# A change to a kernel

A Trainium2 kernel in raw Bass. Each change is traced through the code before it is run; then its result is given, and at the end why.

## The inputs

From the reference program:

~~~python
D_MODEL = 1024
BATCH = 1
SEQ = 256
DEPTH = 2
N_META = 16
BLOCK = 128
N_PAD = BLOCK - N_META
FOX_HEADS = 8
FOX_HEAD_DIM = D_MODEL // 16
FOX_WIDTH = FOX_HEADS * FOX_HEAD_DIM
GLA_HEADS = 4
GLA_WIDTH = D_MODEL // 2
GLA_DV = GLA_WIDTH // GLA_HEADS
GLA_DK = GLA_DV // 2
GLA_KWIDTH = GLA_HEADS * GLA_DK
GLA_GATE_RANK = 16
GLA_GATE_TEMP = 16.0
D_FF = ((8 * D_MODEL // 3 + 127) // 128) * 128
RMS_EPS = 1e-6
SPLIT_SIZES = (FOX_WIDTH, FOX_WIDTH, FOX_WIDTH, FOX_HEADS, GLA_KWIDTH, GLA_KWIDTH, GLA_WIDTH, GLA_GATE_RANK, GLA_WIDTH, D_MODEL, D_MODEL)
N_IN = 3 * FOX_WIDTH + FOX_HEADS + 2 * GLA_KWIDTH + 2 * GLA_WIDTH + GLA_GATE_RANK + 2 * D_MODEL
N_A_LAYERS = DEPTH // 2
N_B_LAYERS = DEPTH - N_A_LAYERS
MEM_TOKENS = 256
D_FF_2 = 2816
HEAD_DIM = 64
MEM_HEADS = 4
MEM_WIDTH = MEM_HEADS * HEAD_DIM
MLSTM_HEADS = 4
MLSTM_HEAD_DIM = 192
MLSTM_WIDTH = MLSTM_HEADS * MLSTM_HEAD_DIM
MLSTM_CHUNK = 128
CONV_WIDTH = 4
HEADS_PER_GROUP = 4
NUM_BUCKETS = 32
def setup_inputs(seed=0):
    out = dict(first_inputs(seed))
    for name, value in second_inputs(seed + 1).items():
        if name != "x":
            out[name + "_2"] = value
    return out
def setup_inputs(seed=0):
    import zlib
    import numpy as np
    out = dict(_drawn_inputs(seed))
    spreads = {}
    factors = {'g_gla_out': 2.799,
     'g_pre_ffn2': 3.656,
     'g_post_ffn2': 5.236,
     'ffn1_norm_2': 8.0,
     'ffn2_norm_2': 8.0,
     'mix_norm_2': 7.617,
     'mem_norm_2': 8.0,
     'mem_q_norm_2': 8.0,
     'mem_k_norm_2': 8.0,
     'a_h_norm_2': 41.966,
     'b_q_norm_2': 42.457,
     'kv_norm_2': 33.094,
     'kv_k_norm_2': 37.492,
     'rel_bias_2': 50.829}
    for name, (base, spread) in spreads.items():
        noise = np.random.default_rng([zlib.crc32(name.encode()), seed]).standard_normal(out[name].shape)
        drawn = base * np.exp(spread * noise) if base else spread * noise
        out[name] = __import__('jax').numpy.asarray(drawn.astype(out[name].dtype))
    for name, factor in factors.items():
        out[name] = (out[name] * factor).astype(out[name].dtype)
    return out
~~~

## The kernel

This version passes the check below. Parts that the changes do not touch are left out, as marked.

~~~python
import math
from contextlib import ExitStack
import numpy as np
import concourse.bass as bass
from concourse import mybir
F32 = mybir.dt.float32
F32R = mybir.dt.float32r
ALU = mybir.AluOpType
ACT = mybir.ActivationFunctionType
AX_X = mybir.AxisListType.X
P = 128
D = 1024
KD = D // P
SEQ = 256
N_META = 16
T1 = N_META + SEQ
DEPTH = 2
D_FF = 2816
NF = D_FF // P
EPS = 1e-6
NEG = -1e30
RING = 7
SLOT = 1024
LEAD = 4
HEAD = 4
TAIL = 3
FOX_HEADS, HD = 8, 64
FOX_W = FOX_HEADS * HD
GLA_HEADS, GLA_DK, GLA_DV = 4, 64, 128
GLA_KW, GLA_W, GATE_RANK = GLA_HEADS * GLA_DK, GLA_HEADS * GLA_DV, 16
SUB = 16
N_SUB = T1 // SUB
SPLIT = (FOX_W, FOX_W, FOX_W, FOX_HEADS, GLA_KW, GLA_KW, GLA_W, GATE_RANK, GLA_W, D, D)
SPLIT_AT = [sum(SPLIT[:i]) for i in range(len(SPLIT))]
ML_HEADS, ML_DK = 4, 192
ML_W = ML_HEADS * ML_DK
MH = ML_DK // 2
MEM_W = 256
DIL_GROUPS = ((128, 1), (512, 4), (2048, 16))
DIL_HEADS = 4
DIL_W = 3 * DIL_HEADS * HD
BUCKETS, MAX_DIST = 32, 2048
TOK_TILES1 = [(0, 128), (128, 128), (256, 16)]
TOK_TILES2 = [(0, 128), (128, 128)]
CONST_W = [("ident", 128), ("mean1024", 128), ("mean128", 128), ("mean64", 128), ("mean192", 128), ("ones", T1),
           ("causal", 384), ("causalT", 256), ("pickd", 2 * 80), ("rep", GLA_HEADS * 128), ("blocks", 4 * 128),
           ("sel", 4 * 128)]
CONST_AT = {}
# ... lines 49 to 52 left out
CONST_N = _at
# ... lines 54 to 65 left out
        for half in range(2):
# ... lines 67 to 92 left out
H_OF_POST = {("f", 0): 1, ("m", 0): 2, ("f", 1): 3, ("f", 2): 4, ("m", 1): 5, ("f", 3): 6}
FILLS = ["f0", "m0", "y0", "f1", "f2", "m1", "y1", "f3", "f4", "a", "f5", "kv", "f6", "b", "f7"]
FILL = {name: i for i, name in enumerate(FILLS)}
H_OF_FILL = dict(f0=0, m0=1, f1=2, f2=3, m1=4, f3=5, f4=6, a=7, f5=8, kv=9, f6=9, b=10, f7=11)
# ... lines 97 to 99 left out
W_IN_AT = dict(zip(("fq", "fk", "fv", "ff", "gq", "gk", "gv", "ga", "gr", "ma", "mb"), SPLIT_AT))
B_ORDER = [0, 2, 4, 1, 3, 5, 6, 7]
def weights(IN):
    out = []
    def cols(key, wd, a, w=P, p=P):
        out.append((key, [(wd.rearrange("(k p) n -> p k n", p=p)[:, :, a:a + w], 0)], p, wd.shape[0] // p, w))
    def ffn(F, gate, up, down):
        for j in range(NF):
            cols(("g", F, j), gate, j * P)
            cols(("u", F, j), up, j * P)
        for f in range(NF):
            out.append((("d", F, f), [(down.rearrange("(f a p) n -> f p a n", p=P, a=1)[f], 0)], P, 1, D))
    for L in range(DEPTH):
        gu = IN["w_ffn1_gu"][L]
# ... lines 114 to 127 left out
        gu = IN["w_ffn2_gu"][L]
        ffn(2 * L + 1, gu[:, 0:D_FF], gu[:, D_FF:2 * D_FF], IN["w_ffn2_down"][L])
    def ffn2(F, pre, l):
        ffn(F, IN[pre + "_w_gate_2"][l], IN[pre + "_w_up_2"][l], IN[pre + "_w_down_2"][l])
    def mem_kv(l):
        for s in range(4):
            cols(("mkv", l, s), IN["w_mem_kv_2"][l], s * P)
# ... lines 135 to 164 left out
    def __init__(self):
        self.own = self.hi = self.lo = self.proj = self.norm = self.ls = self.tv = self.hn = self.step = 0
        self.first, self.banks = 0, 2
def weave(main, sides, count):
    count.step = 0
    for _ in main:
        count.step += 1
        for g in sides:
            next(g, None)
    for g in sides:
        for _ in g:
            for o in sides:
                if o is not g:
                    next(o, None)
class Memory:
    def __init__(self, nc, base):
        self.nc, self.at = nc, base
    def take(self, name, *shape, dt=F32, rows=P):
        t = self.nc.alloc_sbuf_tensor_at(name, [rows] + list(shape), dt, offset=self.at)
        self.at += (4 * math.prod(shape) + 31) // 32 * 32
        assert self.at <= self.nc.sbuf_usable_end, (name, self.at)
        return t[tuple([slice(None)] * (1 + len(shape)))]
    def over(self, name, at, *shape, dt=F32):
        t = self.nc.alloc_sbuf_tensor_at(name, [P] + list(shape), dt, offset=at)
        return t[tuple([slice(None)] * (1 + len(shape)))]
    def pair(self, name, *shape):
        return self.take(name + "_hi", *shape, dt=F32R), self.take(name + "_lo", *shape, dt=F32R)
def program(nc, IN, out):
    ctx = ExitStack()
    sems = {}
    def S(name):
        if name not in sems:
            sems[name] = ctx.enter_context(nc.semaphore(name))
        return sems[name]
    E, A, V, G, Y = nc.tensor, nc.scalar, nc.vector, nc.gpsimd, nc.sync
    plan = weights(IN)
    UNITS = len(plan)
    AT = {key: u for u, (key, *_) in enumerate(plan)}
    full_at, per_slot = [], [0] * RING
    for u, (_, pieces, *_) in enumerate(plan):
        per_slot[u % RING] += 16 * len(pieces)
        full_at.append(per_slot[u % RING])
    fixed = Memory(nc, (nc.sbuf_base + 31) // 32 * 32)
    wlo = fixed.over("wlo", fixed.at, RING, SLOT, dt=F32R)
    wraw = fixed.take("wraw", RING, SLOT)
    whi = fixed.take("whi", RING, SLOT, dt=F32R)
    hT = fixed.take("hT", KD, T1)
    xh, xl = fixed.take("xhi", KD, T1, dt=F32R), fixed.take("xlo", KD, T1, dt=F32R)
    rst, rst2, ry, ssum = (fixed.take(n, T1) for n in ("rst", "rst2", "ry", "ssum"))
    sqb = fixed.take("sqb", 2, T1)
    cst = fixed.take("cst", CONST_N)
    gain1, gain2, gain3 = fixed.take("gain1", 108), fixed.take("gain2", 80), fixed.take("gain3", 72, rows=MH)
    eps = fixed.take("eps", 1)
    bf = fixed.take("bf", 2, rows=FOX_HEADS)
    gbias = fixed.take("gbias", 2, rows=4)
    tab = fixed.take("tab", 12, rows=BUCKETS + 1)
    stat_a, stat_b, cols_a = fixed.take("stat_a", 8), fixed.take("stat_b", 8), fixed.take("cols_a", 8)
    wau = fixed.take("wau", DEPTH, GLA_KW, rows=GATE_RANK)
    BASE = fixed.at
    start = Memory(nc, BASE)
# ... lines 225 to 245 left out
    f1.at += 4 * KD * T1
    ah, al = f1.pair("act", NF, T1)
    sg, su = f1.take("sg", 2, T1), f1.take("su", 2, T1)
    F_END = f1.at
    ms = Memory(nc, max(F_END, m1.at - 8 * D)).take("ms", 2, D)
    T = SEQ
    keep = Memory(nc, BASE)
    memR = keep.take("memR", KD, T)
    early = Memory(nc, keep.at)
    k_sh = keep.take("k_sh", 6, T)
    v_sh = keep.take("v_sh", 2, DIL_W)
    f2 = Memory(nc, keep.at)
    ah2, al2 = f2.pair("act2", NF, T)
    sg2, su2 = f2.take("sg2", 2, T), f2.take("su2", 2, T)
    ma = Memory(nc, keep.at)
    a_qk = ma.take("a_qk", 16, T)
    a_v = ma.take("a_v", 2, ML_W)
    cellp = ma.pair("cellp", 8, T)
    a_hm = ma.pair("a_hm", 2, T)
    a_og = early.take("a_og", 8, T)
    a_km, a_qm = early.take("a_km", 2, T), early.take("a_qm", 2, T)
    assert early.at <= keep.at
    a_vm = ma.take("a_vm", 2, 256)
    xb = [ma.take("xb0", T + 4), ma.take("xb1", T + 4)]
    rowg = ma.take("rowg", 4, T)
    a_mp = ma.pair("a_mp", KD, T)
    wt = [[ma.take("wt00", T), ma.take("wt01", T)], [ma.take("wt10", T), ma.take("wt11", T)]]
# ... lines 273 to 290 left out
    bank = [ctx.enter_context(nc.psum_tensor(f"bank{i}", [P, 512], F32)) for i in range(8)]
    def C(name):
        a, w = CONST_AT[name]
        return cst[:, a:a + w]
    def bank_of(c, i):
        return i if i < c.banks else (i - c.banks) % 2
    def ffn_cols(F):
        return cols1 if F < 3 else cols2
    ident = C("ident")
    full, lo_ready = [S(f"full{i}") for i in range(RING)], [S(f"lo{i}") for i in range(RING)]
    PAR_START = 16 * 24
    cols1, cols2 = (0, T1), (N_META, T1)
    def slab(t, u):
        _, _, rows, a, w = plan[u]
        return t[0:rows, u % RING, 0:a * w].rearrange("p (a b) -> p a b", a=a)
    def flat(t, u):
        _, _, rows, a, w = plan[u]
        return t[0:rows, u % RING, 0:a * w]
    def fill_gain(name):
        if name[0] == "f" and int(name[1]) < 4 or name[0] == "m":
            i = int(name[1])
            L, g = (i, 2) if name[0] == "m" else (i // 2, 4 * (i % 2))
            return lambda k: gain1[:, 16 * g + 8 * L + k:16 * g + 8 * L + k + 1]
        a = dict(f4=0, f6=8, f5=16, f7=24, a=32, b=40, kv=64)[name]
        return lambda k: gain2[:, a + k:a + k + 1]
    def post_gain(kind, i):
        L, g = (i, 3) if kind == "m" else (i // 2, 1 + 4 * (i % 2))
        return lambda k: gain1[:, 16 * g + 8 * L + k:16 * g + 8 * L + k + 1]
    def wait_h(eng, i, k):
        if i == 0:
            eng.wait_ge(S("turned"), 16 + k + 1)
        else:
            eng.wait_ge(S("h"), KD * (i - 1) + k + 1)
    POSTS = [("f", 0), ("m", 0), ("f", 1), ("f", 2), ("m", 1), ("f", 3)]
    def fox_units(L):
        units = []
        for pair in range(4):
            for i, (t0, n) in enumerate(TOK_TILES1):
                for hh in range(2):
                    units.append((pair, i, t0, n, 2 * pair + hh, hh, t0 + n))
        return units
    FOX_N = 24
    MEM_UNITS = [(pair, i, t0, n, 2 * pair + hh, hh) for pair in range(2) for i, (t0, n) in enumerate(TOK_TILES2) for hh in range(2)]
    MEM_N = len(MEM_UNITS)
    def sync_program():
        for u, (key, pieces, rows, a, w) in enumerate(plan):
            if u >= RING:
                Y.wait_ge(S("used"), u - RING + 1)
            for src, c0 in pieces:
                Y.dma_start(slab(wraw, u)[:, :, c0:c0 + src.shape[2]], src).then_inc(full[u % RING], 16)
            if key[0] == "fk" and key[2] == 3:
                L = key[1]
# ... lines 343 to 356 left out
    AUG = 16 * (4 + 2 * FOX_HEADS)
    def gpsimd_program():
        def load(dst, src):
            G.dma_start(dst, src).then_inc(S("par"), 16)
# ... lines 361 to 382 left out
        for L in range(DEPTH):
            u = AT["d", 2 * L, NF - 1]
            G.wait_ge(S("used"), u + 1)
            wait_h(G, 3 * L + 1, KD - 1)
            G.memset(xa, 0.0)
# ... lines 388 to 390 left out
        u = AT["wo", 1, KD - 1]
        G.wait_ge(S("used"), u + 1)
        G.dma_start(ms, IN["mem_2"][0].rearrange("(t p) d -> p t d", p=P)).then_inc(S("mem_in"), 16)
        u = AT["d", 4, NF - 1]
        G.wait_ge(S("used"), u + 1)
        for z in range(2):
            ins = G.memset(xb[z][0:MH, 0:3], 0.0)
        ins.then_inc(S("zero_xb"), 1)
        u = AT["d", 6, NF - 1]
        G.wait_ge(S("used"), u + 1)
        G.dma_start(ohb[0:BUCKETS + 1, :], IN["onehot"]).then_inc(S("onehot"), 16)
        G.wait_ge(S("bias_out"), 16 * 12)
# ... lines 403 to 405 left out
    def tensor_program():
        c = Count()
        def mm(out_, lhsT, rhs, first, last):
            return E.matmul(out_, lhsT, rhs, start=first, stop=last, skip_group_check=True)
        def products(out_, u, w, x, n_k=KD, first=True, last=True, fill=None):
            E.wait_ge(S("hi"), u + 1)
            for k in range(n_k):
                if fill is not None:
                    E.wait_ge(S("xhi"), KD * fill + k + 1)
                mm(out_, w(k, 0), x(k, 0), first and k == 0, False)
            E.wait_ge(lo_ready[u % RING], u // RING + 1)
            for k in range(n_k):
                mm(out_, w(k, 1), x(k, 0), False, False)
            for k in range(n_k):
                if fill is not None:
                    E.wait_ge(S("xlo"), KD * fill + k + 1)
                m = mm(out_, w(k, 0), x(k, 1), False, last and k == n_k - 1)
            return m
        def xin(cols):
            return lambda k, part: (xh, xl)[part][:, k, cols[0]:cols[1]]
        def slab_cols(u, c0, w):
            return lambda k, part: slab((whi, wlo)[part], u)[:, k, c0:c0 + w]
        def stat(cols, b, after=None):
            n = cols[1] - cols[0]
            if after is not None:
                E.wait_ge(S("y"), KD * after + 1)
            E.wait_ge(S("ssum"), 6 * c.norm + 6)
            mm(bank[b][:, 0:n], C("mean1024"), ssum[:, 0:n], True, False)
            E.wait_ge(S("sq"), KD * c.norm + KD)
            mm(bank[b][:, 0:n], C("mean1024"), sqb[:, 1, 0:n], False, True).then_inc(S("stat"), 1)
            c.norm += 1
        def head(slabs, x, fill):
            n = x(0, 0).shape[1]
            def low(k):
                E.wait_ge(S("xlo"), KD * fill + k + 1)
                for b, M, u in slabs:
                    m = mm(bank[b][0:M, 0:n], slab(whi, u)[:, k, 0:M], x(k, 1), False, k == KD - 1)
                    if k == KD - 1:
                        m.then_inc(S("used"), 1)
            for k in range(KD):
                E.wait_ge(S("xhi"), KD * fill + k + 1)
                for b, M, u in slabs:
                    if k == 0:
                        E.wait_ge(S("hi"), u + 1)
                    mm(bank[b][0:M, 0:n], slab(whi, u)[:, k, 0:M], x(k, 0), k == 0, False)
                for b, M, u in slabs:
                    if k == 0:
                        E.wait_ge(lo_ready[u % RING], u // RING + 1)
                    mm(bank[b][0:M, 0:n], slab(wlo, u)[:, k, 0:M], x(k, 0), False, False)
                if k > 0:
                    low(k - 1)
            low(KD - 1)
        def head_projects(keys, x, fill):
            c.first, c.proj = c.proj, c.proj + len(keys)
            if fill in (FILL["a"], FILL["kv"], FILL["b"]):
                wait_h(E, H_OF_FILL[FILLS[fill]], HEAD - 1)
            head([(i, plan[AT[key]][4], AT[key]) for i, key in enumerate(keys)], x, fill)
        def next_bank():
            i = c.proj - c.first
            if i >= c.banks + 2:
                E.wait_ge(S("evac"), c.proj - 1)
            elif i >= c.banks:
                E.wait_ge(S("evac"), c.proj - c.banks + 1)
            c.proj += 1
            return bank_of(c, i)
        def project(key, x, M=P):
            u = AT[key]
            b = next_bank()
            n = x(0, 0).shape[1]
            products(bank[b][0:M, 0:n], u, slab_cols(u, 0, M), x).then_inc(S("used"), 1)
        def turn_values(zb, z, tiles, tb):
            for j, (c0, n) in enumerate(tiles):
                m = E.transpose(bank[tb][0:n, j * P:j * P + P], zb[z][:, c0:c0 + n], ident)
            m.then_inc(S("tv_t"), 1)
            c.tv += 1
        def values(keys, x, zb, tiles, tb, before_turn):
            for i in range(len(keys) + 1):
                if i < len(keys):
                    project(keys[i], x)
                if i > 0:
                    E.wait_ge(S("evac"), c.proj - (1 if i < len(keys) else 0))
                    if c.tv > 0:
                        E.wait_ge(S("tv_c"), c.tv)
                    before_turn()
                    turn_values(zb, (i - 1) % 2, tiles, tb)
                yield
        def headnorms(keys, x, before=lambda: None):
            for i in range(len(keys) + 1):
                if i < len(keys):
                    keys[i]()
                if i > 0:
                    E.wait_ge(S("hn_sq"), c.hn + 1)
                    if c.hn > 0:
                        E.wait_ge(S("hn_out"), c.hn)
                    before()
                    mm(bank[7][:, 0:T], C("mean64"), sqb[:, (i - 1) % 2, 0:T], True, True).then_inc(S("hn_ms"), 1)
                    c.hn += 1
                yield
        def turn_rows(src, rows, t, n0):
            for k in range(KD):
                n = n0 + k
                if n >= 4:
                    E.wait_ge(S("turned"), n - 3)
                E.transpose(bank[4 + n % 4][:, 0:rows], src[0:rows, t, k * P:k * P + P], ident[0:rows, 0:rows]).then_inc(S("turn"), 1)
        def ffn(F):
            cols = ffn_cols(F)
            n = cols[1] - cols[0]
            a_hi, a_lo = (ah, al) if F < 4 else (ah2, al2)
            x, fill = xin(cols), FILL[f"f{F}"]
            head([(2 * j + z, P, AT[name, F, j]) for j in range(2) for z, name in enumerate("gu")], x, fill)
            for j in range(2, NF):
                for z, name in enumerate("gu"):
                    u = AT[name, F, j]
                    if j >= 3:
                        E.wait_ge(S("gu_free"), 2 * NF * F + 2 * (j - 3) + z + 1)
                    products(bank[2 * (j % 3) + z][:, 0:n], u, slab_cols(u, 0, P), x).then_inc(S("used"), 1)
                    if j == 2 and z == 0:
                        stat(cols, 7)
                if F == 4 and 6 <= j < 10:
                    q = j - 6
                    E.wait_ge(S("mem_in"), 16)
                    if q > 0:
                        E.wait_ge(S("mem_turned"), q)
                    for k in range(4):
                        m = E.transpose(bank[6][:, k * P:k * P + P], ms[:, q // 2, (4 * (q % 2) + k) * P:(4 * (q % 2) + k + 1) * P], ident)
                    m.then_inc(S("mem_turn"), 1)
                if F == 4 and j == 12:
                    stat((0, T), 7)
            down(F, cols, n, a_hi, a_lo)
        def down(F, cols, n, a_hi, a_lo):
            tile = lambda t, f: t[:, f, 0:n]
            def three(d, f, u, first, last):
                mm(bank[d][:, 0:n], slab(whi, u)[:, 0, d * P:d * P + P], tile(a_hi, f), first, False)
                mm(bank[d][:, 0:n], slab(wlo, u)[:, 0, d * P:d * P + P], tile(a_hi, f), False, False)
                return mm(bank[d][:, 0:n], slab(whi, u)[:, 0, d * P:d * P + P], tile(a_lo, f), False, last)
            def ready(f):
                u = AT["d", F, f]
                E.wait_ge(lo_ready[u % RING], u // RING + 1)
                E.wait_ge(S("act_lo"), NF * F + f + 1)
                return u
            order = [6, 7, 2, 3, 4, 5, 0, 1]
            u0, u1 = ready(0), ready(1)
            for d in order:
                if d < 6 and d % 2 == 0:
                    E.wait_ge(S("gu_free"), 2 * NF * F + 2 * (NF if d == 0 else NF - 3 + d // 2))
                a = three(d, 0, u0, True, False)
                if d == order[-1]:
                    a.then_inc(S("used"), 1)
                a = three(d, 1, u1, False, False)
                if d == order[-1]:
                    a.then_inc(S("used"), 1)
            for f in range(2, NF - TAIL):
                u = ready(f)
                for d in order:
                    a = three(d, f, u, False, False)
                a.then_inc(S("used"), 1)
            us = [ready(f) for f in range(NF - TAIL, NF)]
            for d in range(KD):
                for q, u in enumerate(us):
                    a = three(d, NF - TAIL + q, u, False, q == TAIL - 1)
                    if d == KD - 1:
                        a.then_inc(S("used"), 1)
                if d < KD - 1:
                    a.then_inc(S("down"), 1)
        def mixer1(L):
            x = xin(cols1)
            def main():
# ... lines 573 to 576 left out
                yield
                E.wait_ge(S("evac"), c.first + 1)
                for q in range(2):
                    b = next_bank()
# ... lines 581 to 596 left out
            def gla():
# ... lines 598 to 609 left out
                H = range(GLA_HEADS)
# ... lines 611 to 740 left out
        def mem_kv(l, mp, zb, before):
            xm = lambda k, part: mp[part][:, k, :]
            def before_turn():
                E.wait_ge(S("hn_out"), c.hn)
                before()
            E.wait_ge(S("mp_lo"), KD * (l + 1))
            yield from headnorms([lambda s=s: project(("mkv", l, s), xm) for s in range(2)], xm, before)
            yield from values([("mkv", l, s) for s in (2, 3)], xm, zb, TOK_TILES2, 7, before_turn)
        def mixer2a():
            x = xin(cols2)
            R = slice(0, MH)
# ... lines 752 to 767 left out
            def sums_read():
                if sums7[0] > 0:
                    E.wait_ge(S("a_abs"), sums7[0])
# ... lines 771 to 799 left out
                    def sums(o, lhs):
                        mm(o[R, 0:T], lhs(0), wt[z][0][:, 0:T], True, False)
                        return mm(o[R, P:T], lhs(1), wt[z][1][:, P:T], False, True)
# ... lines 803 to 841 left out
        def first_project(keys, i, x, fill):
            if i == 0:
                head_projects(keys[0:HEAD], x, fill)
                stat(cols2, 7)
            elif i >= HEAD:
                project(keys[i], x)
        def shared_kv():
            x = xin(cols2)
            keys = [("kv", 0, s) for s in range(12)]
            c.banks = HEAD
            for _ in headnorms([lambda i=i: first_project(keys, i, x, FILL["kv"]) for i in range(6)], x):
                pass
            for _ in values(keys[6:], x, kzb, TOK_TILES2, 7, lambda: E.wait_ge(S("hn_out"), c.hn)):
                pass
        def mixer2b():
# ... lines 857 to 861 left out
            def bias_rows():
                E.wait_ge(S("onehot"), 16)
                for h in range(12):
                    g = h // 4
                    if h >= 2:
                        E.wait_ge(S("b_row_c"), h - 1)
                    E.wait_ge(S("b_tab"), h + 1)
                    mm(bank[4 + h % 2][:, :], tabb[h % 2], ohb[0:BUCKETS + 1, 512 * g:512 * g + 512], True, True).then_inc(S("b_row"), 1)
            def project_b(i):
                first_project(keys, i, x, FILL["b"])
                if i == 0:
                    bias_rows()
            def main():
                yield from headnorms([lambda i=i: project_b(i) for i in range(8)], x)
                yield from mem_kv(1, b_mp, [ohb[:, 0:T], ohb[:, T:2 * T]], lambda: None)
            outs = ((6, 0), (6, T), (5, 0))
            def dilated():
                units = [(h, i) for h in range(DIL_HEADS) for i in range(2)]
                for n in range(len(units) + 2):
                    if n < len(units):
# ... lines 882 to 886 left out
                        W = t0 + P
# ... lines 888 to 962 left out
    def scalar_program():
        c = Count()
        table = [None]
        def exp_ln():
            if table[0] != "exp_ln":
                A.preload_act_table_set("natural_log_exp_and_others")
                table[0] = "exp_ln"
        def own(ins):
            ins.then_inc(S("act"), 1)
            c.own += 1
        def wait_own():
            A.wait_ge(S("act"), c.own)
        def hi_until(n):
            while c.hi < min(n, UNITS):
                u = c.hi
                A.wait_ge(full[u % RING], full_at[u])
                if u >= RING:
                    A.wait_ge(S("used"), u - RING + 1)
                A.activation(flat(whi, u), flat(wraw, u), ACT.Copy).then_inc(S("hi"), 1)
                c.hi += 1
        def ahead(key):
            hi_until(AT[key] + 1 + LEAD)
        def squares(src, n, ready, part=range(KD)):
            for k in part:
                if k == 0:
                    A.wait_ge(S("stat"), c.norm)
                    ready(k)
                    A.activation(ssum[:, 0:n], src(k), ACT.Square).then_inc(S("sq"), 1)
                else:
                    ready(k)
                    if k >= 3:
                        A.wait_ge(S("ssum"), 6 * c.norm + k - 2)
                    A.activation(sqb[:, k % 2, 0:n], src(k), ACT.Square).then_inc(S("sq"), 1)
        def rsqrt(dst, src, done):
            exp_ln()
            own(A.activation(dst, src, ACT.Ln, bias=eps[0:src.shape[0], :]))
            wait_own()
            A.activation(dst, dst, ACT.Exp, scale=-0.5).then_inc(S(done), 1)
        def stat(cols, b, dst=rst):
            exp_ln()
            A.wait_ge(S("stat"), c.norm + 1)
            rsqrt(dst[:, cols[0]:cols[1]], bank[b][:, 0:cols[1] - cols[0]], "rsq")
            c.norm += 1
        def in_squares(name, cols, part=range(KD)):
            squares(lambda k: hT[:, k, cols[0]:cols[1]], cols[1] - cols[0], lambda k: wait_h(A, H_OF_FILL[name], k), part)
        def fill_high(name, cols, k):
            wait_h(A, H_OF_FILL[name], k)
            A.activation(xh[:, k, cols[0]:cols[1]], hT[:, k, cols[0]:cols[1]], ACT.Copy, scale=fill_gain(name)(k)).then_inc(S("xhi"), 1)
        def fill(name, cols, next_unit):
            for k in range(KD):
                if k == 1:
                    hi_until(next_unit + 3)
                if k == 4:
                    hi_until(next_unit + 4)
                fill_high(name, cols, k)
        def down_done(F, d):
            if d < KD - 1:
                A.wait_ge(S("down"), 7 * F + d + 1)
            else:
                A.wait_ge(S("used"), AT["d", F, NF - 1] + 1)
        def post(cols, done, next_unit):
            n = cols[1] - cols[0]
            def ready(k):
                if k == 2:
                    hi_until(next_unit + 3)
                if k == 5:
                    hi_until(next_unit + 4)
                done(k)
            exp_ln()
            squares(lambda k: bank[k][:, 0:n], n, ready)
            stat(cols, 0)
        def log_sigmoid(scr):
            A.wait_ge(S("ls_abs"), c.ls + 1)
            exp_ln()
            own(A.activation(scr, scr, ACT.Exp, scale=-1.0))
            wait_own()
            A.activation(scr, scr, ACT.Ln, bias=1.0).then_inc(S("ls_ln"), 1)
            c.ls += 1
        def ffn(F, nxt):
            cols = ffn_cols(F)
            n = cols[1] - cols[0]
            a_hi, s_g, s_u = (ah, sg, su) if F < 4 else (ah2, sg2, su2)
            in_squares(f"f{F}", cols, range(0, 4))
            hi_until(AT["g", F, 2] + 1)
            in_squares(f"f{F}", cols, range(4, 8))
            hi_until(AT["u", F, 2] + 1)
            stat(cols, 7)
            for j in range(NF):
                if j + 2 < NF:
                    hi_until(AT["u", F, j + 2] + 2)
                silu(F, j, n, s_g)
                if j + 2 < NF:
                    hi_until(AT["u", F, j + 2] + 3)
                act_hi(F, j, n, a_hi, s_u)
                if F == 4 and j == 10:
                    squares(lambda k: memR[:, k, :], T, lambda k: A.wait_ge(S("mem_turned"), 2 + k // 4 + 1))
                if F == 4 and j == 12:
                    stat((0, T), 7, rst2)
            X = AT["d", F, NF - 1] + 1
            for f in range(NF):
                hi_until(min(AT["d", F, f] + 1 + LEAD, X + 2))
            if F < 4:
                post(cols, lambda d: down_done(F, d), X)
            if nxt is not None:
                fill(nxt, cols1 if F < 3 else cols2, X)
        def silu(F, j, n, s_g):
            A.wait_ge(S("gu_free"), 2 * NF * F + 2 * j + 1)
            table[0] = "silu"
            A.activation(s_g[:, j % 2, 0:n], s_g[:, j % 2, 0:n], ACT.Silu).then_inc(S("silu"), 1)
        def act_hi(F, j, n, a_hi, s_u):
            A.wait_ge(S("act_mul"), NF * F + j + 1)
            A.activation(a_hi[:, j, 0:n], s_u[:, j % 2, 0:n], ACT.Copy).then_inc(S("act_hi"), 1)
        def turned(dst, tiles, tb):
            A.wait_ge(S("tv_t"), c.tv + 1)
            for j, (c0, n) in enumerate(tiles):
                ins = A.activation(dst[j][0:n], bank[tb][0:n, j * P:j * P + P], ACT.Copy)
            ins.then_inc(S("tv_c"), 1)
            c.tv += 1
# ... lines 1081 to 1102 left out
        def values(keys, dsts, tiles, tb):
            for i in range(len(keys) + 1):
                if i < len(keys):
                    ahead(keys[i])
                    c.proj += 1
                if i > 0:
                    turned(dsts[i - 1], tiles, tb)
                yield
        def pass_by(keys):
            for key in keys:
                ahead(key)
                c.proj += 1
                yield
        def mixer1(L):
# ... lines 1117 to 1144 left out
            def gla():
                X = [xa, ybuf[:, 5:7, :]]
# ... lines 1147 to 1157 left out
                def prep(n):
                    v = (lambda a: a[:, :, 0:256]) if n < 4 else (lambda a: a)
                    A.wait_ge(S("gl_sub"), 5 * L + n + 1)
                    own(A.activation(v(xa), v(xa), ACT.Abs))
                    wait_own()
                    exp_ln()
                    A.activation(v(xa), v(xa), ACT.Exp, scale=-1.0).then_inc(S("gl_e"), 1)
# ... lines 1165 to 1245 left out
            X = AT["g", 2 * L + 1, 0]
# ... lines 1247 to 1271 left out
        def mem_kv(l, mp, zb, vm):
            A.wait_ge(S("mem_n"), KD)
            for k in range(KD):
                A.activation(mp[0][:, k, :], memR[:, k, :], ACT.Copy, scale=gain2[:, 48 + 8 * l + k:49 + 8 * l + k]).then_inc(S("mp_hi"), 1)
            yield from headnorms(2, [("mkv", l, s) for s in range(2)], zb)
            yield from values([("mkv", l, s) for s in (2, 3)], [[vm[:, i, s * P:s * P + P] for i in range(2)] for s in range(2)], TOK_TILES2, 7)
        def mixer2a():
            R = slice(0, MH)
# ... lines 1280 to 1349 left out
        def shared_kv():
            for _ in headnorms(6, [("kv", 0, s) for s in range(6)], kzb, "kv"):
                pass
            for _ in values([("kv", 0, 6 + s) for s in range(6)], [[v_sh[:, i, s * P:s * P + P] for i in range(2)] for s in range(6)], TOK_TILES2, 7):
                pass
            fill("f6", cols2, AT["g", 6, 0])
        def bias_rows():
            for h in range(12):
                st = bias[:, 2 * (h % 6):2 * (h % 6) + 2, :].rearrange("p a b -> p (a b)")
                A.wait_ge(S("b_row"), h + 1)
                if h >= 6:
                    A.wait_ge(S("bias_out"), 16 * 6)
                A.activation(st, bank[4 + h % 2][:, :], ACT.Copy).then_inc(S("b_row_c"), 1)
                A.wait_ge(S("b_row_c"), h + 1)
                A.dma_start(IN["scratch"][h], st).then_inc(S("bias_out"), 16)
        def mixer2b():
            zb = [ohb[:, 0:T], ohb[:, T:2 * T]]
            def main():
                yield from headnorms(8, [("bq", 0, s) for s in B_ORDER], zb, "b")
                yield from mem_kv(1, b_mp, zb, b_vm)
            def dilated():
                units = [(h, i) for h in range(DIL_HEADS) for i in range(2)]
                for n in range(len(units) + 2):
                    if n < len(units):
                        h, i = units[n]
                        z = n % 2
                        W = TOK_TILES2[i][0] + P
# ... lines 1377 to 1431 left out
    def vector_program():
        c = Count()
        def own(ins):
            ins.then_inc(S("dve"), 1)
            c.own += 1
        def wait_own():
            V.wait_ge(S("dve"), c.own)
        def lo_until(n):
            while c.lo < min(n, UNITS):
                u = c.lo
                V.wait_ge(S("hi"), u + 1)
                V.tensor_tensor(flat(wlo, u), flat(wraw, u), flat(whi, u).bitcast(F32), ALU.subtract).then_inc(lo_ready[u % RING], 1)
                c.lo += 1
        def ahead(key):
            lo_until(AT[key] + 1 + LEAD)
        def add_squares(n, part):
            for k in part:
                V.wait_ge(S("sq"), KD * c.norm + k + 1)
                if k > 1:
                    V.wait_ge(S("ssum"), 6 * c.norm + k - 1)
                V.tensor_tensor(ssum[:, 0:n], ssum[:, 0:n], sqb[:, k % 2, 0:n], ALU.add).then_inc(S("ssum"), 1)
        def rsqrt(dst, src, done):
            u = ry[0:src.shape[0], 0:src.shape[1]]
            own(V.scalar_tensor_tensor(u, src, EPS, dst, ALU.add, ALU.mult))
            wait_own()
            own(V.scalar_tensor_tensor(u, u, -0.5, dst, ALU.mult, ALU.mult))
            wait_own()
            V.scalar_tensor_tensor(dst, u, 1.5, dst, ALU.add, ALU.mult).then_inc(S(done), 1)
        def stat(cols, b, dst=rst):
            V.wait_ge(S("rsq"), c.norm + 1)
            rsqrt(dst[:, cols[0]:cols[1]], bank[b][:, 0:cols[1] - cols[0]], "rstd")
            c.norm += 1
            V.wait_ge(S("rstd"), c.norm)
        def fill_low(name, cols, k):
            V.wait_ge(S("xhi"), KD * FILL[name] + k + 1)
            V.scalar_tensor_tensor(xl[:, k, cols[0]:cols[1]], hT[:, k, cols[0]:cols[1]], fill_gain(name)(k), xh[:, k, cols[0]:cols[1]].bitcast(F32),
                                   ALU.mult, ALU.subtract).then_inc(S("xlo"), 1)
        def post(kind, idx, cols, nxt, ncols, next_unit):
            i = POSTS.index((kind, idx))
            g = post_gain(kind, idx)
            n = cols[1] - cols[0]
            for d in range(KD):
                if 0 < d < KD - 1:
                    add_squares(n, [d])
                V.wait_ge(S("sq"), KD * c.norm + d + 1)
                V.tensor_copy(ybuf[:, d, cols[0]:cols[1]], bank[d][:, 0:n]).then_inc(S("y"), 1)
                if d == 2:
                    lo_until(next_unit + 3)
                if d == 6:
                    lo_until(next_unit + HEAD)
            stat(cols, 0)
            V.wait_ge(S("y"), KD * i + KD)
            for d in range(KD):
                yd = ybuf[:, d, cols[0]:cols[1]]
                own(V.scalar_tensor_tensor(yd, yd, g(d), rst[:, cols[0]:cols[1]], ALU.mult, ALU.mult))
                if d > 0:
                    fill_low(nxt, ncols, d - 1)
                wait_own()
                V.tensor_tensor(hT[:, d, cols[0]:cols[1]], hT[:, d, cols[0]:cols[1]], yd, ALU.add).then_inc(S("h"), 1)
            fill_low(nxt, ncols, KD - 1)
        def log_sigmoid(dst, z, scr):
            V.scalar_tensor_tensor(scr, z, -1.0, z, ALU.mult, ALU.max).then_inc(S("ls_abs"), 1)
            V.wait_ge(S("ls_ln"), c.ls + 1)
            c.ls += 1
            own(V.scalar_tensor_tensor(dst, z, 0.0, scr, ALU.min, ALU.subtract))
            wait_own()
        def to_lo(dst, src, hi, ready, n):
            V.wait_ge(S(ready), n)
            return V.tensor_tensor(dst, src, hi.bitcast(F32), ALU.subtract)
        def ffn(F, nxt):
            cols = ffn_cols(F)
            n = cols[1] - cols[0]
            a_hi, a_lo, s_g, s_u = (ah, al, sg, su) if F < 4 else (ah2, al2, sg2, su2)
            def evac(j, z):
                b = 2 * (j % 3) + z
                V.wait_ge(S("used"), AT["gu"[z], F, j] + 1)
                V.tensor_tensor((s_g, s_u)[z][:, j % 2, 0:n], bank[b][:, 0:n], rst[:, cols[0]:cols[1]], ALU.mult).then_inc(S("gu_free"), 1)
            def mul(j):
                V.wait_ge(S("silu"), NF * F + j + 1)
                V.wait_ge(S("gu_free"), 2 * NF * F + 2 * j + 2)
                V.tensor_tensor(s_u[:, j % 2, 0:n], s_u[:, j % 2, 0:n], s_g[:, j % 2, 0:n], ALU.mult).then_inc(S("act_mul"), 1)
            def act_lo(j):
                V.wait_ge(S("act_hi"), NF * F + j + 1)
                V.tensor_tensor(a_lo[:, j, 0:n], s_u[:, j % 2, 0:n], a_hi[:, j, 0:n].bitcast(F32), ALU.subtract).then_inc(S("act_lo"), 1)
            add_squares(n, range(1, 4))
            lo_until(AT["g", F, 2] + 1)
            add_squares(n, range(4, 7))
            lo_until(AT["u", F, 2] + 1)
            stat(cols, 7)
# ... lines 1521 to 1543 left out
            X = AT["d", F, NF - 1] + 1
            for f in range(NF):
                lo_until(min(AT["d", F, f] + 1 + LEAD, X + 2))
            def done(d):
                if d < KD - 1:
                    V.wait_ge(S("down"), 7 * F + d + 1)
                else:
                    V.wait_ge(S("used"), AT["d", F, NF - 1] + 1)
            if F < 4:
                post("f", F, cols, nxt, cols1 if F < 3 else cols2, X)
            else:
                for d in range(KD):
                    done(d)
                    V.scalar_tensor_tensor(hT[:, d, cols[0]:cols[1]], bank[d][:, 0:n], 0.5, hT[:, d, cols[0]:cols[1]],
                                           ALU.mult, ALU.add).then_inc(S("h"), 1)
                    if nxt is not None:
                        if d == 3:
                            lo_until(X + 3)
                        if d > 0:
                            fill_low(nxt, cols2, d - 1)
                if nxt is not None:
                    fill_low(nxt, cols2, KD - 1)
                    lo_until(X + HEAD)
        def next_bank():
            c.proj += 1
            return bank[bank_of(c, c.proj - 1 - c.first)]
        def took(key):
            V.wait_ge(S("used"), AT[key] + 1)
            return next_bank()
        def begin(banks):
            c.first, c.banks = c.proj, banks
# ... lines 1575 to 1587 left out
        def headnorms(keys, gaincol, dsts, zb, scaled=True, own_fill=None):
            for i in range(len(keys) + 1):
                if i < len(keys):
# ... lines 1591 to 1602 left out
                    if scaled:
                        V.tensor_tensor(zb[i % 2], b[:, 0:T], rst[:, N_META:T1], ALU.mult).then_inc(S("evac"), 1)
                    else:
                        V.tensor_copy(zb[i % 2], b[:, 0:T]).then_inc(S("evac"), 1)
# ... lines 1607 to 1614 left out
        def mixer1(L):
            tv0 = c.tv
            def main():
# ... lines 1618 to 1628 left out
                own(V.tensor_tensor(cum, b[32:40, 0:T1], rst[H8, :], ALU.mult))
                V.tensor_tensor(rst2[0:GATE_RANK, :], b[0:GATE_RANK, 0:T1], rst[0:GATE_RANK, :], ALU.mult).then_inc(S("evac"), 1)
                b = took(("gq", L, 0))
                V.scalar_tensor_tensor(gq[:, 0, :], b[:, 0:T1], GLA_DK ** -0.5, rst, ALU.mult, ALU.mult).then_inc(S("evac"), 1)
                b = took(("gq", L, 1))
                V.scalar_tensor_tensor(gq[:, 1, :], b[:, 0:T1], GLA_DK ** -0.5, rst, ALU.mult, ALU.mult).then_inc(S("evac"), 1)
                for q in range(2):
                    if q == 1:
                        ahead(("gk", L, 1))
                    b = took(("gk", L, q))
                    V.tensor_tensor(gk[:, q, :], b[:, 0:T1], rst, ALU.mult).then_inc(S("evac"), 1)
                yield
                for q in range(2):
# ... lines 1642 to 1685 left out
            def gla():
                X = [xa, ybuf[:, 5:7, :]]
# ... lines 1688 to 1849 left out
        def mem_kv(l, mp, zb, km):
            for k in range(KD):
                V.wait_ge(S("mp_hi"), KD * l + k + 1)
                V.scalar_tensor_tensor(mp[1][:, k, :], memR[:, k, :], gain2[:, 48 + 8 * l + k:49 + 8 * l + k], mp[0][:, k, :].bitcast(F32),
                                       ALU.mult, ALU.subtract).then_inc(S("mp_lo"), 1)
            yield from headnorms([("mkv", l, s) for s in range(2)], lambda i: gain2[:, 74 + l:75 + l], [km[:, i, :] for i in range(2)], zb, scaled=False)
            V.wait_ge(S("hn_out"), c.hn)
            yield from values([("mkv", l, s) for s in (2, 3)], zb, None, T)
        def mixer2a():
            R = slice(0, MH)
# ... lines 1860 to 1978 left out
        def add_out(d, key, nxt):
            V.wait_ge(S("used"), AT[key] + 1)
            V.tensor_tensor(hT[:, d, N_META:T1], bank[4 + d % 4][:, 0:T], hT[:, d, N_META:T1], ALU.add).then_inc(S("h"), 1)
            if d > 0:
                fill_low(nxt, cols2, d - 1)
        def shared_kv():
            for _ in headnorms([("kv", 0, s) for s in range(6)], lambda i: gain2[:, 77:78], [k_sh[:, i, :] for i in range(6)], kzb, own_fill="kv"):
                pass
            V.wait_ge(S("hn_out"), c.hn)
            for _ in values([("kv", 0, 6 + s) for s in range(6)], kzb, rst[:, N_META:T1], T):
                pass
            for k in range(KD):
                fill_low("f6", cols2, k)
            lo_until(AT["g", 6, 0] + HEAD)
        def bias_table():
            for h in range(12):
                if h >= 2:
                    V.wait_ge(S("b_row"), h - 1)
                V.tensor_scalar(rst2[0:BUCKETS + 1, P * (h % 2):P * (h % 2) + P], C("ones")[0:BUCKETS + 1, 0:P], tab[:, h:h + 1], None,
                                ALU.mult).then_inc(S("b_tab"), 1)
            V.wait_ge(S("b_row"), 12)
        def mixer2b():
            zb = [ohb[:, 0:T], ohb[:, T:2 * T]]
            def main():
                gains = lambda i: gain2[:, 76:77] if B_ORDER[i] < 6 else gain2[:, 73:74]
                yield from headnorms([("bq", 0, s) for s in B_ORDER], gains, [b_q[:, s, :] for s in B_ORDER], zb, own_fill="b")
                yield from mem_kv(1, b_mp, zb, b_km)
            def dilated():
                units = [(h, i) for h in range(DIL_HEADS) for i in range(2)]
                for n in range(len(units) + 2):
                    if n < len(units):
                        h, i = units[n]
                        z = n % 2
                        W = TOK_TILES2[i][0] + P
# ... lines 2013 to 2045 left out
        def turn_rows(dst, rows, c0, n0):
            for k in range(KD):
                n = n0 + k
                V.wait_ge(S("turn"), n + 1)
                V.tensor_copy(dst[:, k, c0:c0 + rows], bank[4 + n % 4][:, 0:rows]).then_inc(S("turned"), 1)
# ... lines 2051 to 2053 left out
        for b, (rows, w, dst) in enumerate(((108, P, gain1), (78, P, gain2), (72, MH, gain3))):
# ... lines 2055 to 2091 left out
_SHAPE = (1, SEQ, D)
def kernel(**inputs):
# ... lines 2094 to 2102 left out
    for name, value in given.items():
        a = _np.ascontiguousarray(value)
        arrays[f"in_{name}"] = a
        args[name] = nc.dram_tensor(f"in_{name}", a.shape, _mybir.dt.from_np(a.dtype), kind="ExternalInput").ap()
    args["scratch"] = nc.dram_tensor("bias_scratch", (12, P, 512), F32).ap()
    out = nc.dram_tensor("out_0", _SHAPE, F32, kind="ExternalOutput").ap()
# ... lines 2109 to 2112 left out
~~~

## The check

Each version is built for the chip and then run in the instruction-level simulator with its race detector on. The run must end, and the outputs must be finite and agree with the reference within bounds. A version can fail by a data race, a semaphore race, a deadlock, NaN or inf, wrong values, a read of memory that it has not written, or a refusal by the build. The simulator fills memory that was never written with NaN and refuses most reads of bytes that still belong to an earlier tile.

## Change 1, to the kernel above

~~~diff
--- before.py
+++ after.py
@@ -209,7 +209,8 @@
     wraw = fixed.take("wraw", RING, SLOT)
     whi = fixed.take("whi", RING, SLOT, dt=F32R)
     hT = fixed.take("hT", KD, T1)
-    xh, xl = fixed.take("xhi", KD, T1, dt=F32R), fixed.take("xlo", KD, T1, dt=F32R)
+    xx = fixed.take("xx", 2, KD, T1, dt=F32R)
+    xh, xl = xx[:, 0], xx[:, 1]
     rst, rst2, ry, ssum = (fixed.take(n, T1) for n in ("rst", "rst2", "ry", "ssum"))
     sqb = fixed.take("sqb", 2, T1)
     cst = fixed.take("cst", CONST_N)
@@ -255,7 +256,8 @@
     k_sh = keep.take("k_sh", 6, T)
     v_sh = keep.take("v_sh", 2, DIL_W)
     f2 = Memory(nc, keep.at)
-    ah2, al2 = f2.pair("act2", NF, T)
+    aa2 = f2.take("act2", 2, NF, T, dt=F32R)
+    ah2, al2 = aa2[:, 0], aa2[:, 1]
     sg2, su2 = f2.take("sg2", 2, T), f2.take("su2", 2, T)
     ma = Memory(nc, keep.at)
     a_qk = ma.take("a_qk", 16, T)
@@ -421,6 +423,27 @@
                     E.wait_ge(S("xlo"), KD * fill + k + 1)
                 m = mm(out_, w(k, 0), x(k, 1), False, last and k == n_k - 1)
             return m
+        def wide_products(out_, u, x, xs_):
+            E.wait_ge(S("hi"), u + 1)
+            for k in range(KD):
+                mm(out_, slab(whi, u)[:, k, :], xs_(k), k == 0, False)
+            E.wait_ge(lo_ready[u % RING], u // RING + 1)
+            for k in range(KD):
+                m = mm(out_[:, 0:T], slab(wlo, u)[:, k, :], x(k, 0), False, k == KD - 1)
+            return m
+        def wide_head(slabs, x, xs_, fill):
+            for k in range(KD):
+                E.wait_ge(S("xlo"), KD * fill + k + 1)
+                for b, u in slabs:
+                    if k == 0:
+                        E.wait_ge(S("hi"), u + 1)
+                    mm(bank[b][:, :], slab(whi, u)[:, k, :], xs_(k), k == 0, False)
+                for b, u in slabs:
+                    if k == 0:
+                        E.wait_ge(lo_ready[u % RING], u // RING + 1)
+                    m = mm(bank[b][:, 0:T], slab(wlo, u)[:, k, :], x(k, 0), False, k == KD - 1)
+                    if k == KD - 1:
+                        m.then_inc(S("used"), 1)
         def xin(cols):
             return lambda k, part: (xh, xl)[part][:, k, cols[0]:cols[1]]
         def slab_cols(u, c0, w):
@@ -512,13 +535,20 @@
             n = cols[1] - cols[0]
             a_hi, a_lo = (ah, al) if F < 4 else (ah2, al2)
             x, fill = xin(cols), FILL[f"f{F}"]
-            head([(2 * j + z, P, AT[name, F, j]) for j in range(2) for z, name in enumerate("gu")], x, fill)
+            xs_ = lambda k: xx[:, :, k, N_META:T1]
+            if F < 4:
+                head([(2 * j + z, P, AT[name, F, j]) for j in range(2) for z, name in enumerate("gu")], x, fill)
+            else:
+                wide_head([(2 * j + z, AT[name, F, j]) for j in range(2) for z, name in enumerate("gu")], x, xs_, fill)
             for j in range(2, NF):
                 for z, name in enumerate("gu"):
                     u = AT[name, F, j]
                     if j >= 3:
                         E.wait_ge(S("gu_free"), 2 * NF * F + 2 * (j - 3) + z + 1)
-                    products(bank[2 * (j % 3) + z][:, 0:n], u, slab_cols(u, 0, P), x).then_inc(S("used"), 1)
+                    if F < 4:
+                        products(bank[2 * (j % 3) + z][:, 0:n], u, slab_cols(u, 0, P), x).then_inc(S("used"), 1)
+                    else:
+                        wide_products(bank[2 * (j % 3) + z][:, :], u, x, xs_).then_inc(S("used"), 1)
                     if j == 2 and z == 0:
                         stat(cols, 7)
                 if F == 4 and 6 <= j < 10:
@@ -535,6 +565,9 @@
         def down(F, cols, n, a_hi, a_lo):
             tile = lambda t, f: t[:, f, 0:n]
             def three(d, f, u, first, last):
+                if F >= 4:
+                    mm(bank[d][:, :], slab(whi, u)[:, 0, d * P:d * P + P], aa2[:, :, f, :], first, False)
+                    return mm(bank[d][:, 0:n], slab(wlo, u)[:, 0, d * P:d * P + P], tile(a_hi, f), False, last)
                 mm(bank[d][:, 0:n], slab(whi, u)[:, 0, d * P:d * P + P], tile(a_hi, f), first, False)
                 mm(bank[d][:, 0:n], slab(wlo, u)[:, 0, d * P:d * P + P], tile(a_hi, f), False, False)
                 return mm(bank[d][:, 0:n], slab(whi, u)[:, 0, d * P:d * P + P], tile(a_lo, f), False, last)
@@ -1048,8 +1081,12 @@
             hi_until(AT["u", F, 2] + 1)
             stat(cols, 7)
             for j in range(NF):
+                if F >= 4:
+                    low_half(F, j, 0)
                 if j + 2 < NF:
                     hi_until(AT["u", F, j + 2] + 2)
+                if F >= 4:
+                    low_half(F, j, 1)
                 silu(F, j, n, s_g)
                 if j + 2 < NF:
                     hi_until(AT["u", F, j + 2] + 3)
@@ -1065,6 +1102,12 @@
                 post(cols, lambda d: down_done(F, d), X)
             if nxt is not None:
                 fill(nxt, cols1 if F < 3 else cols2, X)
+        def low_half(F, j, z):
+            i = 2 * NF * F + 2 * j + z
+            A.wait_ge(S("used"), AT["gu"[z], F, j] + 1)
+            if j > 0:
+                A.wait_ge(S("gu_free"), i - 1)
+            A.activation((ry, ssum)[z][:, 0:T], bank[2 * (j % 3) + z][:, T:2 * T], ACT.Copy).then_inc(S("gu_half"), 1)
         def silu(F, j, n, s_g):
             A.wait_ge(S("gu_free"), 2 * NF * F + 2 * j + 1)
             table[0] = "silu"
@@ -1505,7 +1548,14 @@
             def evac(j, z):
                 b = 2 * (j % 3) + z
                 V.wait_ge(S("used"), AT["gu"[z], F, j] + 1)
-                V.tensor_tensor((s_g, s_u)[z][:, j % 2, 0:n], bank[b][:, 0:n], rst[:, cols[0]:cols[1]], ALU.mult).then_inc(S("gu_free"), 1)
+                dst = (s_g, s_u)[z][:, j % 2, 0:n]
+                if F < 4:
+                    V.tensor_tensor(dst, bank[b][:, 0:n], rst[:, cols[0]:cols[1]], ALU.mult).then_inc(S("gu_free"), 1)
+                else:
+                    V.wait_ge(S("gu_half"), 2 * NF * (F - 4) + 2 * j + z + 1)
+                    own(V.tensor_tensor(dst, bank[b][:, 0:T], (ry, ssum)[z][:, 0:T], ALU.add))
+                    wait_own()
+                    V.tensor_tensor(dst, dst, rst[:, cols[0]:cols[1]], ALU.mult).then_inc(S("gu_free"), 1)
             def mul(j):
                 V.wait_ge(S("silu"), NF * F + j + 1)
                 V.wait_ge(S("gu_free"), 2 * NF * F + 2 * j + 2)
@@ -1554,7 +1604,10 @@
             else:
                 for d in range(KD):
                     done(d)
-                    V.scalar_tensor_tensor(hT[:, d, cols[0]:cols[1]], bank[d][:, 0:n], 0.5, hT[:, d, cols[0]:cols[1]],
+                    own(V.scalar_tensor_tensor(hT[:, d, cols[0]:cols[1]], bank[d][:, 0:n], 0.5, hT[:, d, cols[0]:cols[1]],
+                                               ALU.mult, ALU.add))
+                    wait_own()
+                    V.scalar_tensor_tensor(hT[:, d, cols[0]:cols[1]], bank[d][:, T:2 * T], 0.5, hT[:, d, cols[0]:cols[1]],
                                            ALU.mult, ALU.add).then_inc(S("h"), 1)
                     if nxt is not None:
                         if d == 3:
~~~

### Trace

1. Hunks in order.
- `xx` [P,2,KD,T1] replaces two tensors; `xh`, `xl` become its halves. `aa2` [P,2,NF,T] does the same for `ah2`, `al2`.
- PE: `wide_products` and `wide_head` put hi·x_hi in bank columns 0:256 and hi·x_lo in 256:512, then add lo·x_hi to 0:256. They are used for F >= 4.
- PE `three` for F >= 4: two matmuls into `bank[d]`, the first 512 wide.
- ScalarE: `low_half(F,j,z)` copies bank columns 256:512 into `ry` (z=0) or `ssum` (z=1) and increments `gu_half`.
- VectorE `evac`: waits `gu_half`, adds `ry`/`ssum`, scales by `rst`, increments `gu_free`.
- VectorE tail for F >= 4: two adds into `hT`, with `own`/`wait_own` between, then `h`.

2. Layout. One half of `xx` is 8·272·4 = 8704 bytes, a multiple of 32, so the total is that of the two old takes. One half of `aa2` is 22·256·4 = 22528 bytes, also a multiple of 32. No space is added. `xh[:, k, a:b]` keeps its old shape, and writers of `xhi`/`xlo` reach the same bytes under the new views.

3. Operands. `xx[:, :, k, N_META:T1]` has dims [128, 2, 256]: partitions come from dim 0, and 512 moving elements give 512 fp32 outputs, exactly one 2 KiB bank. That meets the Trainium skill's PSUM page on one output per bank. The out operand is [128, 512] against a rhs of 2·256; element counts agree. Whether the builder demands equal dim lists cannot be read from the printed lines.

4. Accumulation bits. With k=0 the wide matmul starts the bank and sets all 512 columns. For k=1..7 it adds on both halves. The wlo products add on 0:256. In `wide_head`, k=1 wide matmuls follow k=0 lo matmuls in the same bank without a start flag, so nothing clears them. The sum of both halves is hi·hi + lo·hi + hi·lo, the old value.

5. Is x_lo ready? `wide_head` waits `xlo` at KD·fill+k+1 for every k, before reading both halves. `wide_products` runs after k=7, so it is covered. In `down`, `ready(f)` waits `act_lo`, which follows `act_hi`. Closed.

6. Bank reuse. For j=3, z=0 PE waits `gu_free` 2·22·F+1, reached only after `evac(0,0)`, which waited `gu_half`; both readers of bank 0 are done. ScalarE's read of the bank is over before VectorE starts there. No bank conflict.

7. `gu_half` counts. F=4, j=0, z=0 waits 1; j=21, z=1 waits 44; F=5 starts from 45. ScalarE increments in the order (0,0),(0,1),(1,0), each once. Counts agree. For i = 2·22·F+2j+z, `gu_free` >= i-1 means that evacuation i-2, the previous reader of the same scratch, has finished. That closes reuse for j > 0. The VectorE loop order over `evac`, `mul` and `act_lo` is left out, so no deadlock claim is made.

8. What guards `low_half` at j=0? `if j > 0:` skips the `gu_free` wait. The only wait left is `A.wait_ge(S("used"), AT["g",4,0] + 1)`. ScalarE has by then passed `stat(cols, 7)`, which waited for the statistics matmul; PE issued that matmul after `wide_head` and the g product of j=2, so `used` is already satisfied. `low_half(4,0,0)` may thus start as soon as ScalarE's queue gets there.

9. Who else touches `ry` then? ScalarE `stat` ends with `A.activation(dst, dst, ACT.Exp, scale=-0.5).then_inc(S("rsq"), 1)`. The next ScalarE instruction with work is `low_half(4,0,0)`, writing `ry[:, 0:256]`. VectorE `stat` does `V.wait_ge(S("rsq"), c.norm + 1)` and then `rsqrt`, with `u = ry[0:src.shape[0], 0:src.shape[1]]`, here `ry[0:128, 0:256]`:
`u = (src + EPS)*dst`, `u = (u * -0.5)*dst`, `dst = (u + 1.5)*dst`.
Two writes and two reads of exactly these bytes follow `rsq`. The ScalarE copy also follows `rsq` in its own queue.

10. Does any wait order the two? VectorE's completion raises `rstd`, but ScalarE does not wait `rstd` in `stat`, in the `ffn` loop or in `low_half`. `hi_until` comes after `low_half(F, j, 0)`, and the `used` wait was already met. In the other direction VectorE waits `gu_half` only in `evac`, after `rsqrt`. Nothing orders a ScalarE write with a VectorE write and read of `ry`. Every engine has its own stream, so this pair is concurrent on every schedule. It corrupts either `rst` or the low half of g 0. The same happens at the start of F=5, 6 and 7.

11. `ssum` at j=0. PE's statistics matmul read it before raising `stat`, and ScalarE waited `stat`. `low_half(4,0,1)` is therefore after that read. Closed there.

12. `ssum` at F=4, j=10. `squares(lambda k: memR[:, k, :], ...)` puts the first square in `ssum`, and VectorE adds to it. The sum must survive until PE's `stat((0, T), 7)` at j=12. Between them ScalarE runs `low_half(4, 11, 1)`, writing `ssum[:, 0:256]` after `used` of unit u 11 and `gu_free` for evacuations through j=10. PE reads `ssum` only after the j=12 products, whose own waits reach back to evacuations of j=9; none waits for ScalarE's step 11 copy. This is a second unordered pair, and it can also overwrite the memory statistic. Where VectorE's adds sit is left out, but the PE read alone suffices.

13. `ry` at j=12. ScalarE `stat((0, T), 7, rst2)` raises `rsq`, then `low_half(4,13,0)` can write `ry`; its `gu_free` wait covers evacuations through (12,0). The place of VectorE's matching `stat` is left out, so this one is only possible.

14. Tail. Both VectorE adds into `hT` are separated by `wait_own`, as the Trainium skill's VectorE page requires for a same-engine read after write. `done(d)` waits PE first. Closed.

15. Weighing. The arithmetic, banks and counts hold. The fault met first is the shared scratch `ry` at the start of F=4: `low_half(4,0,0)` against VectorE's `rsqrt`, unordered on every schedule. The `ssum` clash at j=11 comes later. Forecast: the race detector stops the run on a data race.

Verdict before the run: it fails with a data race (chance of passing: 3 in 100).

### Result

The version failed with a data race.

~~~text
RaceCondition: Single-core race (core 0)
WRITE(ry_56) without proper synchronization with prior op WRITE(ry_56) which is Activation instruction #1084, but this WRITE is only synchronized with Activation instructions through #1083.
Prior Instruction I-23344 : ACT Activation wait:S[used]>=379 out=[dt.float32@ry_56_set:[[272, 128], [1, 256]]] in=[dt.float32@bank0_set+256:[[512, 128], [1, 256]], 0, 1, 0] func=ActivationFunctionType.Copy  update:S[gu_half]++1
Current Instruction I-29884 : DVE TensorScalarPtr wait:S[rsq]>=13 out=[dt.float32@ry_56_set:[[272, 128], [1, 256]]] in=[dt.float32@bank7_set:[[512, 128], [1, 256]], 0.000001, dt.float32@rst_54_set+16:[[272, 128], [1, 256]]] op0=AluOpType.add reverse0=False op1=AluOpType.mult reverse1=False apply_transpose=False is_tensor_scalar_addr=False is_scalar_tensor_tensor=True is_tensor_tensor_scan=False negate_second_output=False  update:S[dve]++1
~~~

## Trying a fix

Steps 9 and 10 found it: Activation #1084 is `low_half(4, 0, 0)` writing `ry`, and the DVE instruction waiting `rsq` >= 13 is `rsqrt`'s first write of `ry`. The halves need scratch no statistic shares, which also cures step 12's `ssum`; `wau`'s bytes serve after `mixer1`.

~~~diff
--- before.py
+++ after.py
@@ -221,4 +221,5 @@
     tab = fixed.take("tab", 12, rows=BUCKETS + 1)
     stat_a, stat_b, cols_a = fixed.take("stat_a", 8), fixed.take("stat_b", 8), fixed.take("cols_a", 8)
+    lows = fixed.over("lows", fixed.at, 2, SEQ)
     wau = fixed.take("wau", DEPTH, GLA_KW, rows=GATE_RANK)
     BASE = fixed.at
@@ -1108,5 +1109,5 @@
             if j > 0:
                 A.wait_ge(S("gu_free"), i - 1)
-            A.activation((ry, ssum)[z][:, 0:T], bank[2 * (j % 3) + z][:, T:2 * T], ACT.Copy).then_inc(S("gu_half"), 1)
+            A.activation(lows[:, z, :], bank[2 * (j % 3) + z][:, T:2 * T], ACT.Copy).then_inc(S("gu_half"), 1)
         def silu(F, j, n, s_g):
             A.wait_ge(S("gu_free"), 2 * NF * F + 2 * j + 1)
@@ -1554,5 +1555,5 @@
                 else:
                     V.wait_ge(S("gu_half"), 2 * NF * (F - 4) + 2 * j + z + 1)
-                    own(V.tensor_tensor(dst, bank[b][:, 0:T], (ry, ssum)[z][:, 0:T], ALU.add))
+                    own(V.tensor_tensor(dst, bank[b][:, 0:T], lows[:, z, :], ALU.add))
                     wait_own()
                     V.tensor_tensor(dst, dst, rst[:, cols[0]:cols[1]], ALU.mult).then_inc(S("gu_free"), 1)
~~~

`lows` takes 2·256·4 = 2048 bytes per partition, exactly what `wau` reserves, so no address moves. Its reuse is ordered by `gu_half` and `gu_free`, and no statistic touches it. Two risks rest on left-out lines: a later use of `wau`, unlikely since it is sized for `mixer1`'s gate, and a VectorE order that puts a later `evac` before `mul(j)`, which would deadlock against `act_hi`. The fix probably passes. Chance of passing: 77 in 100.

The patched version passed the check.

The run confirms that separate scratch removes the clash and that no deadlock hides behind it; it was not run on a chip. The patch cures the fault and adds no wait. It gives up no part of the change and mends the borrowed `ssum` too, which no run tested alone. That `wau`'s bytes are free after `mixer1` was a guess at left-out lines, and the passing run bears it out for this check.

## Why change 1 failed

The rule comes from the check's message, that a write must be synchronized with the prior write, and from the Trainium skill's architecture page: engines run independent streams, and only semaphores order them. In the printed lines before the change only VectorE's `rsqrt` used `ry`, so VectorE's own waits protected it.

A chip can be harmed: a copy landing before `rsqrt` ends can spoil the low half or `rst`; one landing after the last read of `ry` does no damage (not run).

The trace in hindsight. The forecast was right, and steps 8 to 10 decided it. Step 10's "It corrupts either `rst` or the low half of g 0" is false as stated: a third order, the copy after VectorE's last read of `ry`, leaves both intact. The lack of ordering is certain, the damage is not.

Step 12's "the PE read alone suffices" claims too much: PE's `stat` waits `ssum`, which VectorE's adds raise, so whether that read is ordered after the copy rests on left-out VectorE lines, and no run reported the pair. The patched version no longer has it, since `low_half` writes `lows`; step 13's doubt about `ry` goes the same way. The first run already settled step 3's doubt about [128, 512] against 2·256, since that version was built and ran up to the race. The patched version's pass settles, for this check, the deadlock question that step 7 left open.

To carry over. When a new producer on another engine borrows an existing scratch buffer, check every earlier user of that buffer against the first trip, above all where a guard such as `if j > 0:` skips the wait, and then against any statistic computed in mid-loop.
